# A change to a kernel

A Trainium2 kernel in raw Bass. Each change is traced through the code before it is run; then its result is given, and at the end why.

## The inputs

From the reference program:

~~~python
D_MODEL = 2048
BATCH = 1
SEQ = 256
DEPTH = 2
N_GROUPS = 4
GROUP_WIDTH = D_MODEL // N_GROUPS
HEAD_DIM = 64
N_HEADS = GROUP_WIDTH // HEAD_DIM
D_FF = ((8 * D_MODEL + 3 * 256 - 1) // (3 * 256)) * 256
RET_CHUNK = 128
HGRN_CHUNK = 32
MLSTM_CHUNK = 64
CONV_WIDTH = 4
ROPE_BASE = 10000.0
RWKV_W_LORA = 64
RWKV_A_LORA = 64
RWKV_V_LORA = 32
RWKV_G_LORA = 128
RWKV_DECAY_SCALE = 0.6065306597126334
RWKV_LN_EPS = 64e-5
NORM_EPS = 1e-6
RET_SPLIT = (GROUP_WIDTH,) * 4
HGRN_SPLIT = (GROUP_WIDTH,) * 4
MLSTM_SPLIT = (GROUP_WIDTH,) * 4 + (N_HEADS, N_HEADS)
RWKV_SPLIT = (GROUP_WIDTH,) * 3 + (RWKV_W_LORA, RWKV_A_LORA, RWKV_G_LORA)
GROUP_COLS = (sum(RET_SPLIT), sum(HGRN_SPLIT), sum(MLSTM_SPLIT), sum(RWKV_SPLIT))
N_IN = sum(GROUP_COLS)
DEPTH_2 = 1
A_HEADS = 16
A_HEAD_DIM = 64
A_KV_GROUPS = 4
A_REP = A_HEADS // A_KV_GROUPS
A_WIDTH = A_HEADS * A_HEAD_DIM
A_KV_WIDTH = A_KV_GROUPS * A_HEAD_DIM
CMP_BLOCK = 32
CMP_STRIDE = 16
CMP_HIDDEN = 4 * A_HEAD_DIM
def setup_inputs(seed=0):
    out = dict(first_inputs(seed))
    for name, value in second_inputs(seed + 1).items():
        if name != "x":
            out[name + "_2"] = value
    return out
def setup_inputs(seed=0):
    import zlib
    import numpy as np
    out = dict(_drawn_inputs(seed))
    spreads = {}
    factors = {'mlstm_conv_b': 3.406,
     'mlstm_i_bias': 8.0,
     'rwkv_k_k': 8.0,
     'rwkv_ln_b': 4.562,
     'b_ada_2': 8.0,
     'g_pre_2': 8.0,
     'g_post_2': 25.586,
     'pe_ck_2': 32.959,
     'pe_cv_2': 64.0}
    for name, (base, spread) in spreads.items():
        noise = np.random.default_rng([zlib.crc32(name.encode()), seed]).standard_normal(out[name].shape)
        drawn = base * np.exp(spread * noise) if base else spread * noise
        out[name] = jnp.asarray(drawn.astype(out[name].dtype))
    for name, factor in factors.items():
        out[name] = (out[name] * factor).astype(out[name].dtype)
    return out
~~~

## The kernel

This version passes the check below. Parts that the changes do not touch are left out, as marked.

~~~python
from contextlib import ExitStack
import numpy as np
import concourse.bass as bass
from concourse import mybir
F32 = mybir.dt.float32
F32R = mybir.dt.float32r
I32 = mybir.dt.int32
ALU = mybir.AluOpType
ACT = mybir.ActivationFunctionType
AX = mybir.AxisListType
P = 128
T = 256
D = 2048
KT = D // P
GW = 512
GT = GW // P
# ... lines 17 to 23 left out
RING = 4
BODY = 8
NEG = -1e30
EPS = 1e-6
LN_EPS = 64e-5
class Signal:
    def __init__(self, ctx, nc, name):
        self.sem = ctx.enter_context(nc.semaphore(name))
        self.base = 0
        self.seen = 0
    def up(self, times=1):
        self.seen += times
        return self.sem, 1
    def at(self, k):
        return self.sem, self.base + k
# ... lines 39 to 43 left out
def done(eng, ins, sig):
    ins.then_inc(*sig.up())
    eng.wait_ge(*sig.now())
class Core:
# ... lines 48 to 58 left out
        self.landed = [ctx.enter_context(nc.semaphore(f"slab_landed_{i}")) for i in range(RING)]
# ... lines 60 to 67 left out
        self.dve_step = self.sig("dve_step")
        self.pool_step = self.sig("pool_step")
    def sb(self, name, shape, dt=F32):
        return self.ctx.enter_context(self.nc.sbuf_tensor(name, shape, dt))
    def sig(self, name):
        if name not in self.signals:
            self.signals[name] = Signal(self.ctx, self.nc, name)
        return self.signals[name]
    def end(self):
        for s in self.signals.values():
            s.close()
class Load:
    def __init__(self, core, name):
        if name not in core.loads:
            core.loads[name] = [core.ctx.enter_context(core.nc.semaphore(name)), 0]
        self.rec = core.loads[name]
    def start(self, eng, dst, src):
        self.rec[1] += 16
        eng.dma_start(dst, src).then_inc(self.rec[0], 16)
    def all(self):
        return self.rec[0], self.rec[1]
class Stream:
    def __init__(self, core, total, turn):
        self.core = core
        self.turn = turn
        self.n_slabs = total
        self.slot = SK * CW
        self.prefetched = 0
        self.split = 0
        self.start = None
    def reached(self, eng, signal, g, i=None):
        eng.wait_ge(signal, self.start + g + 1 + (0 if i is None else i * self.turn))
    def landed(self, eng, g, i=None):
        n = self.start + g
        eng.wait_ge(self.core.landed[n % RING], 16 * (n // RING + 1) + (0 if i is None else i * (16 * self.turn // RING)))
    def place(self, sp, g, i=None):
        n = (self.start + g) % RING
        dst = self.core.ring[:, n, :]
        sp.dma_start(*self.ends(dst, g, i)).then_inc(self.core.landed[n], 16)
    def prefetch(self, sp, n=None):
        if self.start is None:
            self.start = self.core.slabs
        n = min(RING if n is None else n, self.n_slabs)
        for g in range(self.prefetched, n):
            self.place(sp, g)
        self.prefetched = max(self.prefetched, n)
    def load_slab(self, sp, g, i=None):
# ... lines 115 to 125 left out
    def high(self, act, g, i=None):
        core = self.core
        if g >= 2:
            self.reached(act, core.slab_used, g - 2, i)
        self.landed(act, g, i)
        at = slice(0, self.slot)
        core.nc.scalar.activation(core.w_hi[:, g % 2, at], core.ring[:, (self.start + g) % RING, at], ACT.Copy)\
            .then_inc(core.hi_ready, 1)
    def low(self, eng, g, i=None, ops=None):
        core = self.core
        self.reached(eng, core.hi_ready, g, i)
        at = slice(0, self.slot)
        (ops or core.nc.vector).tensor_tensor(core.w_lo[:, g % 2, at], core.ring[:, (self.start + g) % RING, at],
                                              core.w_hi[:, g % 2, at].bitcast(F32), ALU.subtract).then_inc(core.lo_ready, 1)
    def used(self, eng, g, i=None):
# ... lines 141 to 163 left out
class Linear(Stream):
    def __init__(self, core, mats, k, col0, cols, dst, kind="copy", func=ACT.Copy, src=None, x0=0, tail=None, row0=0, unrolled=False):
# ... lines 166 to 191 left out
    def ahead(self, eng, part, epilogue, after):
        split = dict(high=self.high, low=self.low)[part]
        for g in range(self.split, 2):
            split(eng, g)
        assert self.post is None or self.ahead_trips <= 0
        def step(g, i):
            if g + 2 < self.n_slabs:
# ... lines 199 to 204 stand in the diff
                if self.post is not None and part == "high" and q:
                    _, turn, _ = self.where(q - 1, i)
                    free = self.core.free[(q - 1) % 2]
                    eng.wait_ge(free.sem, free.base + turn + 2)
                    self.post.early_square(eng, q - 1)
# ... lines 210 to 222 left out
        at = q // self.m * CB + (0 if i is None else i * (self.body // self.m * CB))
# ... lines 224 to 228 left out
    def act_epilogue(self, act, q, i):
        core, nc = self.core, self.core.nc
        par, turn, at = self.where(q, i)
# ... lines 232 to 238 left out
        nc.scalar.activation(tmp, core.ps[:, CB * par:CB * par + n, T:2 * T], ACT.Copy).then_inc(core.cross_copied.sem, 1)
# ... lines 240 to 248 left out
    def dve_epilogue(self, dve, q, i):
        core, nc = self.core, self.core.nc
        par, turn, at = self.where(q, i)
# ... lines 252 to 263 left out
        elif self.kind in ("times", "plus"):
            dve.wait_ge(core.summed.sem, core.summed.base + q + 1 + trip)
            nc.vector.tensor_tensor(dst, self.src_tiles[:, bass.ds(at, n), :], tmp,
                                    ALU.mult if self.kind == "times" else ALU.add).then_inc(free.sem, 1)
        elif self.kind == "gate" and par == 1:
# ... lines 269 to 278 stand in the diff
            first_split, self.split = self.split, 2
# ... lines 280 to 285 stand in the diff
                load_trips = (self.n_chunks * slabs - RING) // BODY
                if load_trips > 0:
                    with sp.Fori(0, load_trips) as i:
                        for g in range(RING, RING + BODY):
                            self.load_slab(sp, g, i)
                for g in range(RING + max(load_trips, 0) * BODY, self.n_slabs):
# ... lines 292 to 294 left out
            def _(pe):
                def chunk(q, i):
                    par, turn, _ = self.where(q, i)
                    pe.wait_ge(core.free[par].sem, core.free[par].base + turn + 1)
                    for s in range(slabs):
                        g = q * slabs + s
                        self.reached(pe, core.lo_ready, g, i)
                        if lead is not None and q == 0:
                            pe.wait_ge(*lead.ready.at(s + 1))
                        for k in range(SK):
                            kk = s * SK + k
                            first, last = kk == 0, kk == self.kt - 1
# ... lines 307 to 319 left out
            def _(act):
                act.sem_inc(core.free[0].sem, 1)
                act.sem_inc(core.free[1].sem, 1)
                if lead is not None:
                    lead.act(act, self, first_split)
                self.ahead(act, "high", self.act_epilogue, after)
            @block.vector
            def _(dve):
                if lead is not None:
                    lead.dve(dve, self, first_split)
                self.ahead(dve, "low", self.dve_epilogue, after)
# ... lines 331 to 349 left out
    def __init__(self, core, w, k, pairs, x0=0, row0=0):
        self.w, self.pairs, self.x0, self.row0 = w, pairs, x0, row0
        self.ks = k // P // 2
        super().__init__(core, 2 * len(pairs), 0)
        self.slot = self.ks * self.PAIR
        self.pieces = [(g, c, part) for g in range(self.n_slabs) for c in range(self.tiles(g)) for part in range(2)]
# ... lines 356 to 364 left out
        self.after = after
        self.issued = dict(pe=0, act=0, sp=0, pool=0)
        self.begun = {"act": False, "sp": False, "pool": False}
        self.goal, self.planned, self.first_split = [], 0, self.split
# ... lines 369 to 386 left out
        first = not self.begun[name]
        self.begun[name] = True
# ... lines 389 to 416 left out
        _, dst, func = self.pairs[q]
# ... lines 418 to 437 left out
        ops = self.core.nc.gpsimd
# ... lines 439 to 470 left out
    def __init__(self, core, w, x, dst):
        self.w, self.x, self.dst = w, x, dst
        super().__init__(core, 2 * self.SLABS, 4)
# ... lines 474 to 487 left out
        at = slice(2 * (g % 4), 2 * (g % 4) + 2)
# ... lines 489 to 500 left out
    def run(self, after, post, pool, trig=None, ahead=RING):
# ... lines 502 to 588 left out
def split_stage(core, sources, add=None, x0=0):
    nc = core.nc
    high, summed = core.sig("x_high"), core.sig("normed")
    src = [x[:, n:n + 4, :] for x in sources for n in range(0, x.shape[1], 4)]
    with nc.Block() as block:
        @block.scalar
        def _(act):
            for q, x in enumerate(src):
                if add is not None:
                    act.wait_ge(*summed.at(q + 1))
                nc.scalar.activation(core.x_hi[:, x0 + 4 * q:x0 + 4 * q + 4, :], x, ACT.Copy).then_inc(*high.up())
        @block.vector
        def _(dve):
            if add is not None:
                for q, x in enumerate(src):
                    nc.vector.tensor_tensor(x, x, add[:, 4 * q:4 * q + 4, :], ALU.add).then_inc(*summed.up())
            for q, x in enumerate(src):
                dve.wait_ge(*high.at(q + 1))
                nc.vector.tensor_tensor(core.x_lo[:, x0 + 4 * q:x0 + 4 * q + 4, :], x, core.x_hi[:, x0 + 4 * q:x0 + 4 * q + 4, :].bitcast(F32),
                                        ALU.subtract)
    core.end()
LEVELS = 8
def constants():
    i = np.arange(P)
# ... lines 613 to 621 stand in the diff
            d, half = o % width, rot // 2
            if d < half:
                r[o + half, o] = -1
            elif d < rot:
# ... lines 626 to 629 left out
    c["rot_b"] = rotation(P, 32)
    for g in range(2):
        dup = (i[:, None] == g * HD + i[None, :] % HD).astype(np.float64)
# ... lines 633 to 639 stand in the diff
    c["ret_cos_sin"] = np.concatenate([np.cos(ang), np.sin(ang)], 1)
    lg = np.log1p(-np.exp2(-5.0 - np.arange(NH)))
    low = np.tile(t[None, :], (P, 1)) - i[:, None]
    causal = (low >= 0)
    dec = np.where(causal[None], np.exp(lg[:, None, None] * np.maximum(low, 0)[None]), 0) * HD ** -0.5
# ... lines 645 to 664 left out
    for tt in range(2):
# ... lines 666 to 683 left out
    at, n = {}, 0
    for k, v in c.items():
        at[k] = (n, v.shape[1])
        n += v.shape[1]
    return np.concatenate(list(c.values()), 1), at, sum(c[k].shape[1] for k in small), small
class Tiles:
    def __init__(self, ap):
        self.ap = ap
# ... lines 692 to 695 left out
    def flat(self, t0, n):
        return self.ap.rearrange("p a b -> p (a b)")[:, t0 * T:t0 * T + n]
N_ARENA = 68
P_AT, MIX_AT, S_AT = 0, 16, 32
LAYER_VECTORS = dict(norm_pre_mix=16, norm_post_mix=16, norm_pre_ffn=16, norm_post_ffn=16, hgrn_norm_w=4, mlstm_conv_w=32,
                     mlstm_conv_b=8, mlstm_norm_w=4, rwkv_mu=14, rwkv_w0=4, rwkv_a0=4, rwkv_k_k=4, rwkv_k_a=4, rwkv_r_k=4,
                     rwkv_ln_w=4, rwkv_ln_b=4, rwkv_v0=4, mlstm_i_bias=1, mlstm_f_bias=1, hgrn_lb_logits=4)
LAYER_N = sum(LAYER_VECTORS.values()) + 1
SECOND_VECTORS = dict(b_ada_2=48, g_pre_2=16, g_post_2=16, c_2=16)
SECOND_N = sum(SECOND_VECTORS.values())
def vector_columns(names):
    at, out = 0, {}
# ... lines 708 to 714 left out
        _, self.const_at, n_small, self.small = constants()
        self.consts = consts
# ... lines 717 to 720 left out
        self.par = self.sb("vectors", [P, 2, LAYER_N])
        self.par2 = self.sb("second_vectors", [P, SECOND_N + 48])
        self.bounds = self.sb("bounds", [P, 3, GT])
        self.chunk_w = self.sb("chunk_w", [P, 4, 4])
        self.cs = self.sb("small_consts", [P, n_small])
# ... lines 726 to 736 left out
    def flat(self, t0, n):
        assert n <= (N_ARENA - t0) * T
        return self.arena[:, :, :].rearrange("p a b -> p (a b)")[:, t0 * T:t0 * T + n]
# ... lines 740 to 747 left out
def root_mean(m, sums, out, n, eps=EPS):
    bias = m.const("eps")[:, 0:1] if eps == EPS else m.const("eps")[:, 1:2]
    return m.nc.scalar.activation(out, sums, ACT.Sqrt, bias=bias, scale=1.0 / n)
QUARTERS = [slice(4 * q, 4 * q + 4) for q in range(4)]
class Post:
    def __init__(self, m, src, weight, x, acc, sq, reloaded=None):
        self.m, self.src, self.weight, self.x, self.reloaded = m, src, weight, x, reloaded
        self.acc, self.sq = acc, sq
        self.squares, self.summed, self.scaled = m.sig("squares"), m.sig("early_summed"), m.sig("scaled")
    def early_square(self, act, q):
        if q == 2:
            act.wait_ge(*self.summed.at(1))
        to = self.acc if q == 0 else self.sq
        self.m.nc.scalar.activation(to, self.src[:, QUARTERS[q], :], ACT.Square).then_inc(*self.squares.up())
    def scale(self, act, q, squared=None):
        if squared is not None:
            act.wait_ge(*self.squares.at(squared))
        for k in range(4 * q, 4 * q + 4):
            x = self.src[:, k, :]
            ins = self.m.nc.scalar.activation(x, x, ACT.Copy, scale=self.weight[:, k:k + 1])
        ins.then_inc(*self.scaled.up())
# ... lines 769 to 776 left out
class Lead:
    def __init__(self, m, post, weight, x, shift=None, landed=None, ada=None):
        self.m, self.post, self.weight, self.x, self.shift, self.landed, self.ada = m, post, weight, x, shift, landed, ada
        self.inv = m.tmp[:, 1, 0:2, :]
        names = ("squares", "mean_sums", "root", "scaled", "added", "normed", "x_high", "x_ready", "ada_summed", "ada_scaled")
        (self.squares, self.sums, self.root, self.scaled, self.added, self.normed, self.high, self.ready, self.ada_summed,
         self.ada_scaled) = (m.sig(n) for n in names)
    def first(self):
# ... lines 785 to 787 left out
    def pe(self, pe):
        m, post, n = self.m, self.post, self.first()
        mm = m.nc.tensor.matmul
        def total(bank, tiles, first, last):
            for k, x in enumerate(tiles):
                ins = mm(m.ps[:, bank, 0:T], m.const("ones"), x, start=first and k == 0, stop=last and k == len(tiles) - 1)
            return ins
        def ada_part(part):
# ... lines 796 to 802 stand in the diff
            total(0, [post.x[:, k, :] for k in range(4)], False, True).then_inc(*self.sums.up())
        if self.ada is not None:
            ada_part(0)
        if self.weight is None:
            return
        for q in range(4):
            pe.wait_ge(*self.squares.at(n + q + 1))
            ins = total(1, [self.squared(q)[:, k, :] for k in range(4)], q == 0, q == 3)
        ins.then_inc(*self.sums.up())
        if self.ada is not None:
            ada_part(1)
    def act(self, act, stream, first_split):
        m, nc, post, n = self.m, self.m.nc, self.post, self.first()
        def square(q):
# ... lines 817 to 823 stand in the diff
                act.wait_ge(*self.ada_scaled.at(1))
            for k in range(4 * q, 4 * q + 4):
                ins = nc.scalar.activation(self.x[:, k, :], m.h[:, k, :], ACT.Copy, scale=self.weight[:, k:k + 1])
            ins.then_inc(*self.scaled.up())
        def high(q):
            at = QUARTERS[q]
            act.wait_ge(*self.normed.at(q + 1))
            if self.shift is None:
                ins = nc.scalar.activation(m.x_hi[:, at, :], self.x[:, at, :], ACT.Copy)
            else:
                for k in range(4 * q, 4 * q + 4):
                    ins = nc.scalar.activation(m.x_hi[:, k, :], self.x[:, k, :], ACT.Identity, bias=self.shift[:, k:k + 1])
            ins.then_inc(*self.high.up())
        if post is not None:
            nc.scalar.activation(post.x[:, 0:4, :], post.src[:, QUARTERS[3], :], ACT.Square).then_inc(*self.squares.up())
            post.scale(act, 2)
            post.scale(act, 3, 1)
            act.wait_ge(*self.sums.at(1))
            root_mean(m, m.ps[:, 0, 0:T], self.inv[:, 0, :], D).then_inc(*self.root.up())
            if stream is not None:
# ... lines 844 to 866 stand in the diff
        def ada_part(part):
            at = slice(24 * self.ada + 12 * part, 24 * self.ada + 12 * part + 12)
            dve.wait_ge(*self.ada_summed.at(part + 1))
            ins = nc.vector.tensor_tensor(ada[:, at], m.ps[:, 4 + part, 12 * part:12 * part + 12], m.second("b_ada_2")[:, at], ALU.add)
            if self.ada == 1:
                done(dve, ins, m.dve_step)
# ... lines 873 to 877 left out
        if post is not None:
            dve.wait_ge(*self.root.at(1))
            done(dve, nc.vector.reciprocal(self.inv[:, 0, :], self.inv[:, 0, :]), m.dve_step)
            for q, at in enumerate(QUARTERS):
                if q >= 2:
                    dve.wait_ge(*self.scaled.at(q - 1))
                x = post.src[:, at, :]
                done(dve, nc.vector.tensor_tensor(x, x, bcast(self.inv[:, 0, :], 4), ALU.mult), m.dve_step)
                if q == 0 and post.reloaded is not None:
                    dve.wait_ge(*post.reloaded.all())
# ... lines 888 to 894 left out
        def low(q):
            dve.wait_ge(*self.high.at(q + 1))
            if self.shift is None:
                at = QUARTERS[q]
                ins = nc.vector.tensor_tensor(m.x_lo[:, at, :], self.x[:, at, :], m.x_hi[:, at, :].bitcast(F32), ALU.subtract)
            else:
                for k in range(4 * q, 4 * q + 4):
                    ins = nc.vector.scalar_tensor_tensor(m.x_lo[:, k, :], self.x[:, k, :], self.shift[:, k:k + 1],
                                                         m.x_hi[:, k, :].bitcast(F32), ALU.add, ALU.subtract)
            ins.then_inc(*self.ready.up())
        def norm(q):
# ... lines 906 to 922 stand in the diff
            ada_part(1)
        low(3)
def head_norm_stage(m, o, dst, gate, weight=None, bias=None, bonus=None, eps=EPS, center=False, weave=Idle()):
    nc = m.nc
    sq = m.flat(S_AT, GT * T)
    inv = m.flat(S_AT + 4, GT * T)
# ... lines 929 to 931 left out
    with nc.Block() as block:
# ... lines 933 to 945 left out
        def _(sp):
            weave.sp(sp, 1)
        @block.gpsimd
        def _(pool):
            weave.pool(pool, 1)
        @block.scalar
        def _(act):
            if center:
                act.wait_ge(*centred.at(1))
            nc.scalar.activation(sq, of, ACT.Square).then_inc(*squares.up())
            weave.act(act, 0)
            act.wait_ge(*sums.at(1))
            root_mean(m, m.banks(0, 2), inv, HD, eps).then_inc(*root.up())
            weave.act(act, 1)
# ... lines 960 to 993 left out
    for tt in range(2):
# ... lines 995 to 1002 left out
    cs = m.flat(S_AT + 12, 2 * T)
# ... lines 1004 to 1007 left out
    rotated, scaled, qk_ready = m.sig("rotated"), m.sig("scaled"), m.sig("qk_ready")
# ... lines 1009 to 1012 left out
        def _(sp):
            tables.start(sp, cs, m.const_dram("ret_cos_sin"))
            tables.start(sp, decay, m.const_dram("ret_decay").rearrange("p (h n) -> p h n", h=NH))
            weave.sp(sp, GT + 1)
# ... lines 1017 to 1039 left out
        def _(pool):
            weave.pool(pool, GT + 1)
        @block.scalar
        def _(act):
            nc.scalar.activation(g, g, ACT.Silu)
            act.wait_ge(*v_turned.at(1))
            nc.scalar.activation(vt, m.ps[:, 4:6, :], ACT.Copy).then_inc(*v_ready.up())
            weave.act(act, GT)
            act.wait_ge(*o_done.at(GT))
            nc.scalar.activation(q, m.banks(0, 2).rearrange("p (a b) -> p a b", b=T), ACT.Copy)
            weave.act(act, GT + 1)
# ... lines 1051 to 1069 left out
    done(act, m.nc.scalar.activation(out, out, ACT.Exp, scale=-1.0), m.act_step)
    m.nc.scalar.activation(out, out, ACT.Ln, bias=1.0).then_inc(*log_part.up())
# ... lines 1072 to 1085 left out
    at = m.tmp[:, 0, 0, 0:2 * NH].rearrange("p (a b) -> p a b", a=2)
# ... lines 1087 to 1091 left out
    biased, log_part, den_ready = m.sig("gates_biased"), m.sig("log_part"), m.sig("den_ready")
# ... lines 1093 to 1095 left out
    ones = m.const("ones")
    with nc.Block() as block:
        @block.sync
        def _(sp):
            moved.start(sp, log_f, m.tmp[NH:2 * NH, 1, 0, :])
            tables.start(sp, mask, m.const_dram("mlstm_mask"))
            weave.sp(sp, GT + 3)
# ... lines 1103 to 1140 left out
        def _(pool):
            weave.pool(pool, GT + 3)
# ... lines 1143 to 1181 left out
            done(dve, nc.vector.tensor_tensor_scan(cum, m.const("ones")[0:NH, 0:1].broadcast_to([NH, T]), log_f, 0.0,
                                                   ALU.mult, ALU.add), step)
# ... lines 1184 to 1228 left out
    log_part, odds_ready = m.sig("log_part"), m.sig("odds_ready")
# ... lines 1230 to 1238 left out
        def _(sp):
            tables.start(sp, levels, m.const_dram("hgrn_levels").rearrange("p (l t) -> p l t", l=LEVELS))
            weave.sp(sp, HGRN_STEPS - 1)
        @block.gpsimd
        def _(pool):
            weave.pool(pool, HGRN_STEPS - 1)
# ... lines 1245 to 1342 left out
                    last = nc.vector.tensor_scalar(f[:, j, :], f[:, j, :], par["log_odds"][:, j:j + 1], None, ALU.add)
# ... lines 1344 to 1347 left out
                    last = nc.vector.tensor_scalar(f[:, j, :], f[:, j, :], par["log_lb"][:, j:j + 1], None, ALU.add)
                done(dve, last, step)
            for j in range(GT):
                last = nc.vector.tensor_tensor_scan(ls[:, j, :], m.const("ones")[:, 0:1].broadcast_to([P, T]), f[:, j, :], 0.0,
                                                    ALU.mult, ALU.add)
# ... lines 1353 to 1393 left out
def rwkv_inputs_stage(m, par, w, first, weave, stored=None):
# ... lines 1395 to 1407 left out
    shifted, lora_in, lora_out, gates = m.sig("shifted"), m.sig("lora_in"), m.sig("lora_out"), m.sig("lora_gates")
    v_mix, kk_raw, squares, sums, root = m.sig("v_mix"), m.sig("kk_raw"), m.sig("squares"), m.sig("mean_sums"), m.sig("root")
    bounded = m.sig("variance")
    bonus_in, bonus_sum, cum_ready, exps = m.sig("bonus_in"), m.sig("bonus_sum"), m.sig("cum_ready"), m.sig("decay_ready")
    def tile(b, j):
        return m.ps[:, b + j // 2, j % 2 * T:j % 2 * T + T]
# ... lines 1414 to 1425 left out
        def _(pool):
            weave.pool(pool, 6)
# ... lines 1428 to 1573 left out
        hh, tt = divmod(x, 2)
# ... lines 1575 to 1579 left out
        def _(sp):
            for n, name in enumerate(("low8", "up8", "low_off", "up_strict")):
                tables.start(sp, masks[:, n, :], m.const_dram(name))
            for n, name in enumerate(("up_incl", "up_incl_neg")):
                tables.start(sp, incl[:, 4 + n, :], m.const_dram(name))
            weave.sp(sp, SOLVE_STEPS - 1)
        @block.gpsimd
        def _(pool):
            weave.pool(pool, SOLVE_STEPS - 1)
# ... lines 1589 to 1600 left out
            def at(bank, x):
                return m.ps[:, bank, x * CHUNK:(x + 1) * CHUNK]
# ... lines 1603 to 1656 left out
        def _(act):
            for n, x in enumerate((vt, kht, nbt, kdt)):
                act.wait_ge(*turned.at(n + 1))
                nc.scalar.activation(x, m.ps[:, 2 * n % 6:2 * n % 6 + 2, :], ACT.Copy, scale=-1.0 if n == 2 else 1.0)\
                    .then_inc(*token_major.up())
            weave.act(act, SOLVE_STEPS - 1)
# ... lines 1663 to 1712 left out
def rwkv_output_stage(m, weave):
    nc = m.nc
    rd, kh, bh = m.a(P_AT, GT), m.a(P_AT + 4, GT), m.a(S_AT + 12, GT)
    vt, kht, nbt, _ = m.token_major()
# ... lines 1717 to 1723 left out
    low = m.flat(P_AT + 12, 1024).rearrange("p (q x n) -> p q x n", q=2, n=P)
# ... lines 1725 to 1729 left out
    with nc.Block() as block:
# ... lines 1731 to 1816 left out
        def _(sp):
            weave.sp(sp, OUTPUT_STEPS - 1)
        @block.gpsimd
        def _(pool):
            weave.pool(pool, OUTPUT_STEPS - 1)
        @block.scalar
        def _(act):
            weave.act(act, 0)
            act.wait_ge(*turned.at(1))
            nc.scalar.activation(xt, m.banks(4, 2).rearrange("p (a b) -> p a b", b=T), ACT.Copy).then_inc(*x_ready.up())
            weave.act(act, OUTPUT_STEPS - 2)
            act.wait_ge(*o_done.at(GT))
            nc.scalar.activation(rd, m.banks(4, 2).rearrange("p (a b) -> p a b", b=T), ACT.Copy)
            weave.act(act, OUTPUT_STEPS - 1)
        @block.vector
        def _(dve):
# ... lines 1833 to 1859 left out
            for j in range(GT):
# ... lines 1861 to 1863 left out
                for q in range(2):
                    last = tt_(by_head(low[:, q, :, :]), m.ps[:, 2 * q:2 * q + 2, 0:T].rearrange("p h (t n) -> p h t n", n=P),
# ... lines 1866 to 1891 stand in the diff
            done(dve, tt(e[:, 1, :], e[:, 1, :], inv, ALU.mult), step)
# ... lines 1893 to 1902 stand in the diff
               [2, 1, 1, 1, 1, 1, 1, 1, 1], [2, 64])
# ... lines 1904 to 1916 stand in the diff
    for l in range(2):
        first = l == 0
        rwk = following
        hgrn = Woven(m, a["w_in"][l], D, column_pairs(starts[1], there.each(0, 16)))
# ... lines 1921 to 1924 left out
        gate_up = Linear(m, [a["w_ffn_gate"][l], a["w_ffn_up"][l]], D, 0, DFF, m.a(0, FT), "gate")
        down = Down(m, a["w_ffn_down"][l], m.a(0, FT), m.a(FT, KT))
# ... lines 1927 to 1933 stand in the diff
        def reload(sp):
# ... lines 1935 to 1941 stand in the diff
            small.update({n: a["rwkv_" + n][0] for n in ("v_down", "v_up")})
        hgrn.plan(RWKV_SHARES[0])
        rwkv_inputs_stage(m, {n: vec(l, "rwkv_" + n) for n in ("mu", "w0", "a0", "k_k", "k_a", "r_k", "v0")}, small, first, hgrn,
                          None if first else stored)
        hgrn.plan(RWKV_SHARES[1])
# ... lines 1947 to 1974 left out
        post = Post(m, m.a(P_AT, 16), vec(l, "norm_post_mix"), m.a(MIX_AT, KT), m.a(60, 4), m.a(64, 4), reloaded)
        out_ret.run(gate_up, moves=reload, post=post)
        lead = Lead(m, post, vec(l, "norm_pre_ffn"), m.a(MIX_AT, KT))
        ada_program, ada_move = ada_products(m, a["w_ada_2"][0], l, lead.ready.at(4))
        gate_up.run(down, pool=ada_program, lead=lead)
        following = rwkv_projection(m, a, 1) if first else after
        post = Post(m, m.a(FT, KT), vec(l, "norm_post_ffn"), m.a(0, KT), m.a(20, 4), m.a(24, 4))
        if first:
            down.run(following, post, ada_move)
            lead = Lead(m, post, vec(1, "norm_pre_mix"), m.a(0, KT), ada=0)
        else:
            ada = m.second("ada")
            trig = Trig(m, a["positions_2"])
            def beside(pool):
                ada_move(pool)
                trig.pool(pool)
            down.run(following, post, beside, trig)
            lead = Lead(m, post, ada[:, 16:32], m.a(0, KT), shift=ada[:, 0:16], ada=1)
    return lead
G4 = 4
NCMP = 15
BR = ("ks", "kw")
class Trig:
    def __init__(self, m, positions):
        self.m, self.positions = m, positions
        self.ang, self.n, self.mag = m.tmp[:, 0, 0:2, :], m.tmp[:, 0, 2:4, :], m.tmp[:, 1, 0:2, :]
        self.pos, self.freq = m.tmp[:, 1, 2, :], m.tmp[:, 1, 3, 0:2]
        self.load = Load(m, "tables_landed")
        self.reduced = m.sig("shifted")
# ... lines 2004 to 2006 left out
    def pool(self, pool):
        m, ang, n, mag = self.m, self.ang, self.n, self.mag
        ts, tt, step = m.nc.gpsimd.tensor_scalar, m.nc.gpsimd.tensor_tensor, m.pool_step
# ... lines 2010 to 2014 left out
        pool.wait_ge(*self.load.all())
# ... lines 2016 to 2025 left out
    def act(self, act):
        trig = self.m.v_first[:, :, :].rearrange("p (b c) t -> p b c t", b=2)
        act.wait_ge(*self.reduced.at(1))
        done(act, self.m.nc.scalar.activation(self.mag, self.ang, ACT.Abs), self.m.act_step)
        self.m.nc.scalar.activation(trig[:, :, 1, :], self.ang, ACT.Sin)
        done(act, self.m.nc.scalar.activation(trig[:, :, 0, :], self.mag, ACT.Sin, scale=-1.0, bias=self.m.const("eps")[:, 2:3]), self.m.act_step)
def ada_tile(m, k):
    return m.flat(60, 2048)[:, k * P:k * P + P] if k < 16 else m.spare[:, k // 2 - 8, k % 2 * P:k % 2 * P + P]
def ada_products(m, w, half, begun):
# ... lines 2035 to 2038 left out
    landed = [Load(m, f"ada_weights_landed_{n}") for n in range(2)]
    step = m.pool_step
# ... lines 2041 to 2043 left out
    def program(pool):
# ... lines 2045 to 2049 left out
        pool.wait_ge(*begun)
# ... lines 2051 to 2104 left out
        def _(pool):
            weave.pool(pool, 3)
# ... lines 2107 to 2175 left out
    rotated, scaled, ready = m.sig("rotated"), m.sig("scaled"), m.sig("qk_ready")
# ... lines 2177 to 2206 left out
        def _(sp):
            weave.sp(sp, len(jobs))
        @block.gpsimd
        def _(pool):
            weave.pool(pool, len(jobs))
# ... lines 2212 to 2239 left out
def attention_stage(m, units, masks, scale, s_at, pt_at, weave, cmp=None):
# ... lines 2241 to 2244 left out
    small = m.tmp[:, 0, 0, :]
    scores, read, tops, exps, probs, turned, stored, o_done, o_read = (
        m.sig(n) for n in ("scores", "scores_read", "row_max", "exps", "weights", "v_turned", "v_ready", "o_done", "o_read"))
# ... lines 2248 to 2257 left out
    with nc.Block() as block:
        @block.sync
        def _(sp):
            for dst, src in masks["loads"]:
                load.start(sp, dst, src)
            weave.sp(sp, 3 * len(units))
        @block.gpsimd
        def _(pool):
            weave.pool(pool, 3 * len(units))
        @block.tensor
        def _(pe):
            def score(u):
                tt, items, _, _ = units[u]
                L = (tt + 1) * P
# ... lines 2272 to 2281 left out
            for u, (tt, items, outs, _) in enumerate(units):
                L = (tt + 1) * P
# ... lines 2284 to 2317 left out
        def _(act):
            def finish(u):
                weave.act(act, 3 * u)
                tt, _, _, dst = units[u]
                L = (tt + 1) * P
# ... lines 2323 to 2336 left out
            for u, (tt, items, _, _) in enumerate(units):
                L = (tt + 1) * P
# ... lines 2339 to 2353 left out
        def _(dve):
            step = m.dve_step
            dve.wait_ge(*load.all())
            def first(u):
                tt, items, _, _ = units[u]
                L = (tt + 1) * P
# ... lines 2360 to 2375 left out
            def second(u):
                tt, items, _, _ = units[u]
                L = (tt + 1) * P
# ... lines 2379 to 2406 left out
        def _(dve):
            nc.vector.tensor_tensor(dst, dst, x, ALU.add)
# ... lines 2409 to 2433 left out
    qkv.run(beside_a, pool=fetch, moves=store, lead=lead)
# ... lines 2435 to 2450 left out
        for tt in range(2):
# ... lines 2452 to 2460 left out
    add = [masks[:, tt * T:(tt + 1) * T] for tt in range(2)]
    def cmp_scores(u, hh):
        j, tt, r = u // 2, u % 2, slice(HD * hh, HD * hh + HD)
        return m.arena[r, j, tt * P:(tt + 1) * P], kcd[r, j // 2 * NCMP:(j // 2 + 1) * NCMP]
    beside_a.plan(ATTENTION_A_SHARES[2])
    attention_stage(m, units, dict(add=add, loads=[(x, m.const_dram(f"{n}{tt}")) for n, xs in (("causal", add), ("cmp", cmask))
                                                   for tt, x in enumerate(xs)]),
                    HD ** -0.5, 36, 44, beside_a,
                    dict(scores=cmp_scores, values=lambda u: vc[:, u // 4 * HD:(u // 4 + 1) * HD], mask=cmask, gates=gates))
# ... lines 2470 to 2479 left out
        for tt in range(2):
# ... lines 2481 to 2485 left out
    attention_stage(m, units, dict(add=addb, loads=[(addb[tt], m.const_dram(f"dilated{tt}")) for tt in range(2)]),
                    P ** -0.5, 16, 24, beside_b)
# ... lines 2488 to 2504 left out
def last_stage(m, lead, out_stored, result):
    with m.nc.Block() as block:
        @block.sync
        def _(sp):
            for q, at in enumerate(QUARTERS):
                sp.wait_ge(*lead.added.at(q + 1))
                out_stored.start(sp, result[:, at, :], m.h[:, at, :])
            sp.wait_ge(*out_stored.all())
        @block.tensor
        def _(pe):
            lead.pe(pe)
        @block.scalar
        def _(act):
            lead.act(act, None, 1)
        @block.vector
        def _(dve):
            lead.dve(dve, None, 1)
# ... lines 2522 to 2536 left out
def feature_major(x):
    return np.ascontiguousarray(x.T.reshape(-1, P, x.shape[0]).transpose(1, 0, 2))
# ... lines 2539 to 2560 stand in the diff
    from concourse.bass_utils import run_bass_kernel_spmd
    nc = bacc.Bacc("TRN2", target_bir_lowering=False, num_devices=1)
    arrays = {name: np.asarray(inputs[name]) for name in IN_PLACE}
    arrays["x"] = feature_major(np.asarray(inputs["x"])[0])
    arrays["layer_vectors"] = np.stack([pack(inputs, LAYER_VECTORS, layer) for layer in range(2)], 1)
# ... lines 2566 to 2570 left out
    aps = {k: nc.dram_tensor(f"in_{k}", v.shape, mybir.dt.from_np(v.dtype), kind="ExternalInput").ap() for k, v in arrays.items()}
    out = nc.dram_tensor("out", (P, KT, T), F32, kind="ExternalOutput").ap()
    aps["stream"] = nc.dram_tensor("stream", (P, KT, T), F32, kind="Internal").ap()
# ... lines 2574 to 2577 left out
~~~

## The check

Each version is built for the chip and then run in the instruction-level simulator with its race detector on. The run must end, and the outputs must be finite and agree with the reference within bounds. A version can fail by a data race, a semaphore race, a deadlock, NaN or inf, wrong values, a read of memory that it has not written, or a refusal by the build. The simulator fills memory that was never written with NaN and refuses most reads of bytes that still belong to an earlier tile.

## Change 1, to the kernel above

~~~diff
--- before.py
+++ after.py
@@ -199,6 +199,8 @@
                 split(eng, g + 2, i)
             elif g == self.n_slabs - 2:
                 self.split_next(eng, part, after)
+            if self.beside is not None and i is None:
+                self.beside(eng, part, self.n_slabs - 1 - g)
             if g % self.slabs == self.slabs - 1:
                 q = g // self.slabs
                 epilogue(eng, q, i)
@@ -269,10 +271,10 @@
             dve.wait_ge(core.summed.sem, core.summed.base + q + 1 + trip)
             dve.wait_ge(core.free[0].sem, core.free[0].base + turn + 2)
             nc.vector.tensor_tensor(dst, core.tmp[:, 0, 0:n, :], tmp, ALU.mult).then_inc(free.sem, 1)
-    def run(self, after=None, ahead=RING, pool=None, moves=None, lead=None, post=None):
+    def run(self, after=None, ahead=RING, pool=None, moves=None, lead=None, post=None, inputs=None, beside=None):
         core, nc = self.core, self.core.nc
         slabs, trips = self.slabs, self.trips
-        self.post = post
+        self.post, self.beside = post, beside
         self.begin(after)
         if lead is not None:
             assert self.split < 2 and self.n_slabs > 2
@@ -280,6 +282,8 @@
         with nc.Block() as block:
             @block.sync
             def _(sp):
+                if inputs is not None:
+                    inputs(sp)
                 self.prefetch(sp)
                 if moves is not None:
                     moves(sp)
@@ -613,9 +617,10 @@
     t = np.arange(T)
     head = i // HD
     c = {}
+    c["ones"] = np.ones((P, P))
+    c["eps"] = np.tile(np.array([[EPS, LN_EPS, np.pi / 2, 0.0]]), (P, 1))
     c["ident"] = np.eye(P)
     c["head_ones"] = (head[:, None] == head[None, :])
-    c["ones"] = np.ones((P, P))
     def rotation(width, rot):
         r = np.zeros((P, P))
         for o in range(P):
@@ -633,7 +638,6 @@
         c[f"dup{g}"] = dup
         c[f"rot_dup{g}"] = dup @ rotation(HD, 16)
     c["eye_pair"] = (i[:, None] % HD == np.arange(HD)[None, :])
-    c["eps"] = np.tile(np.array([[EPS, LN_EPS, np.pi / 2]]), (P, 1))
     small = list(c)
     inv = (10000.0 ** (-np.arange(HD // 2, dtype=np.float32) / np.float32(HD // 2))).astype(np.float32)
     ang = (t.astype(np.float32)[None, :] * inv[i % (HD // 2)][:, None]).astype(np.float32)
@@ -796,7 +800,9 @@
             for k in range(12 * part, 12 * part + 12):
                 ins = mm(m.ps[:, 4 + part, k:k + 1], ada_tile(m, k), m.const("ones")[:, 0:1], start=True, stop=True)
             ins.then_inc(*self.ada_summed.up())
-        if post is not None:
+        if post is None:
+            pe.wait_ge(*self.landed["ones"].all())
+        else:
             total(0, [post.acc[:, 0, :]], True, False)
             total(0, [post.sq[:, k, :] for k in range(4)], False, False)
             pe.wait_ge(*self.squares.at(1))
@@ -817,7 +823,7 @@
             if post is not None:
                 act.wait_ge(*self.added.at(q + 1))
             else:
-                act.wait_ge(*self.landed[q].all())
+                act.wait_ge(*self.landed["x"][q].all())
             nc.scalar.activation(self.squared(q), m.h[:, QUARTERS[q], :], ACT.Square).then_inc(*self.squares.up())
         def scale(q):
             if self.ada == 1 and q == 0:
@@ -844,23 +850,28 @@
                 stream.high(act, 1)
         if self.weight is None:
             return
-        square(0)
-        scale(0)
-        square(1)
-        scale(1)
-        square(2)
-        square(3)
-        scale(2)
+        for q in range(4):
+            square(q)
+            if post is not None and q < 2:
+                scale(q)
+        if post is None:
+            stream.high(act, 0)
+            act.wait_ge(*self.landed["ones"].all())
+        else:
+            scale(2)
         act.wait_ge(*self.sums.at(n + 1))
         root_mean(m, m.ps[:, 1, 0:T], self.inv[:, 1, :], D).then_inc(*self.root.up())
-        scale(3)
-        if first_split == 0:
-            stream.high(act, 0)
-        high(0)
         if post is None:
             stream.high(act, 1)
-        for q in range(1, 4):
+        else:
+            scale(3)
+            if first_split == 0:
+                stream.high(act, 0)
+        for q in range(4):
             high(q)
+    def pool(self, pool, stream):
+        for g in range(2):
+            stream.low(pool, g, ops=self.m.nc.gpsimd)
     def dve(self, dve, stream, first_split):
         m, nc, post, n = self.m, self.m.nc, self.post, self.first()
         ada = m.second("ada")
@@ -906,17 +917,22 @@
             dve.wait_ge(*self.scaled.at(2 * n + q + 1))
             x = self.x[:, QUARTERS[q], :]
             nc.vector.tensor_tensor(x, x, bcast(self.inv[:, 1, :], 4), ALU.mult).then_inc(*self.normed.up())
+        if post is None:
+            dve.wait_ge(*self.landed["vectors"].all())
+            for q in range(4):
+                dve.wait_ge(*self.landed["x"][q].all())
+                for k in range(4 * q, 4 * q + 4):
+                    ins = nc.vector.tensor_scalar(self.x[:, k, :], m.h[:, k, :], self.weight[:, k:k + 1], None, ALU.mult)
+                ins.then_inc(*self.scaled.up())
         dve.wait_ge(*self.root.at(n + 1))
         done(dve, nc.vector.reciprocal(self.inv[:, 1, :], self.inv[:, 1, :]), m.dve_step)
         norm(0)
-        if first_split == 0:
+        if post is not None and first_split == 0:
             stream.low(dve, 0)
         norm(1)
         low(0)
         norm(2)
         low(1)
-        if post is None:
-            stream.low(dve, 1)
         norm(3)
         low(2)
         if self.ada is not None:
@@ -1866,26 +1882,30 @@
                                mask4(incl[q]), ALU.mult)
                 last.then_inc(*evacuated.up())
     m.end()
-def lower_bounds_stage(m, logits, one_less, log_odds, log_lb):
-    nc = m.nc
-    t = m.flat(S_AT, 8 * GT).rearrange("p (a b) -> p a b", b=GT)
-    e, top, s, inv, lb = t[:, 0:2, :], t[:, 2, :], t[:, 3, :], t[:, 4, :], t[:, 5, :]
-    shifted, exps, bounds, logs = m.sig("shifted"), m.sig("decay_ready"), m.sig("lora_in"), m.sig("log_part")
-    with nc.Block() as block:
-        @block.scalar
-        def _(act):
-            act.wait_ge(*shifted.at(1))
-            nc.scalar.activation(e, e, ACT.Exp).then_inc(*exps.up())
-            act.wait_ge(*bounds.at(1))
-            nc.scalar.activation(log_odds, one_less, ACT.Ln)
-            nc.scalar.activation(log_lb, s, ACT.Ln).then_inc(*logs.up())
-        @block.vector
-        def _(dve):
-            tt, step = nc.vector.tensor_tensor, m.dve_step
+class Bounds:
+    def __init__(self, m, logits, one_less, log_odds, log_lb):
+        self.m, self.logits, self.one_less, self.log_odds, self.log_lb = m, logits, one_less, log_odds, log_lb
+        t = m.flat(S_AT, 8 * GT).rearrange("p (a b) -> p a b", b=GT)
+        self.e, self.top, self.s, self.inv, self.lb = t[:, 0:2, :], t[:, 2, :], t[:, 3, :], t[:, 4, :], t[:, 5, :]
+        self.shifted, self.exps, self.bounds, self.logs = m.sig("shifted"), m.sig("decay_ready"), m.sig("lora_in"), m.sig("log_part")
+    def act(self, act, left):
+        fn, e = self.m.nc.scalar.activation, self.e
+        if left == 5:
+            act.wait_ge(*self.shifted.at(1))
+            fn(e, e, ACT.Exp).then_inc(*self.exps.up())
+        elif left == 3:
+            act.wait_ge(*self.bounds.at(1))
+            fn(self.log_odds, self.one_less, ACT.Ln)
+            fn(self.log_lb, self.s, ACT.Ln).then_inc(*self.logs.up())
+    def dve(self, dve, left):
+        nc, step = self.m.nc, self.m.dve_step
+        tt, e, top, s, inv, lb, logits = nc.vector.tensor_tensor, self.e, self.top, self.s, self.inv, self.lb, self.logits
+        if left == 6:
             done(dve, tt(top, logits[0], logits[1], ALU.max), step)
             tt(e[:, 0, :], logits[0], top, ALU.subtract)
-            done(dve, tt(e[:, 1, :], logits[1], top, ALU.subtract), shifted)
-            dve.wait_ge(*exps.at(1))
+            tt(e[:, 1, :], logits[1], top, ALU.subtract).then_inc(*self.shifted.up())
+        elif left == 4:
+            dve.wait_ge(*self.exps.at(1))
             done(dve, tt(s, e[:, 0, :], e[:, 1, :], ALU.add), step)
             done(dve, nc.vector.reciprocal(inv, s), step)
             tt(e[:, 0, :], e[:, 0, :], inv, ALU.mult)
@@ -1893,10 +1913,12 @@
             done(dve, tt(lb, e[:, 0, :], e[:, 1, :], ALU.add), step)
             done(dve, tt(lb, lb, e[:, 0, :], ALU.subtract), step)
             nc.vector.tensor_scalar(s, lb, 2.0 ** -63, None, ALU.max)
-            done(dve, nc.vector.tensor_scalar(one_less, lb, -1.0, 1.0, ALU.mult, ALU.add), bounds)
-            dve.wait_ge(*logs.at(1))
-            tt(log_odds, log_odds, log_lb, ALU.subtract)
-    m.end()
+            nc.vector.tensor_scalar(self.one_less, lb, -1.0, 1.0, ALU.mult, ALU.add).then_inc(*self.bounds.up())
+        elif left == 2:
+            dve.wait_ge(*self.logs.at(1))
+            tt(self.log_odds, self.log_odds, self.log_lb, ALU.subtract)
+    def __call__(self, eng, part, left):
+        (self.act if part == "high" else self.dve)(eng, left)
 def rwkv_projection(m, a, layer):
     return Linear(m, [a["w_in"][layer]], D, 6160, 1792, m.a(P_AT, 14))
 RWKV_SHARES = ([0, 8, 3, 2, 4, 8, 3], [2] + [1, 1, 0, 0, 0, 0, 0, 1, 0, 0, 0, 0, 0, 1, 0, 1, 0, 1, 0, 1] * (GT // 2),
@@ -1904,13 +1926,13 @@
 HGRN_SHARES = ([4] * 5 + [2, 1, 1, 1, 3] * GT + [0], [3, 68])
 MLSTM_SHARES = ([6, 2, 7] + [6] * GT + [2], [2, 64])
 RETENTION_SHARES = ([8] + [8] * GT + [3], [3, 64])
-def first_block(m, a, after, landed, following, late):
+def first_block(m, a, after, landed, following, inputs):
     col = vector_columns(LAYER_VECTORS)
     def vec(layer, name):
         o, n = col[name]
         return m.par[:, layer, o:o + n]
     one_less, log_odds, log_lb = (m.bounds[:, n, :] for n in range(3))
-    lower_bounds_stage(m, [vec(0, "hgrn_lb_logits"), vec(1, "hgrn_lb_logits")], one_less, log_odds, log_lb)
+    bounds = Bounds(m, [vec(0, "hgrn_lb_logits"), vec(1, "hgrn_lb_logits")], one_less, log_odds, log_lb)
     starts = (0, 2048, 4096, 6160)
     here, there = Tiles(m.a(P_AT, 16)), Tiles(m.h[:, :, :])
     stored, reloaded = Load(m, "stream_stored"), Load(m, "stream_reloaded")
@@ -1927,7 +1949,8 @@
         stream = a["x"] if first else a["stream"]
         def store(sp):
             if first:
-                sp.wait_ge(*late.all())
+                sp.wait_ge(*landed["consts"].all())
+                sp.wait_ge(*landed["second"].all())
             else:
                 sp.wait_ge(*lead.added.at(4))
                 stored.start(sp, stream, m.h[:, :, :])
@@ -1935,7 +1958,10 @@
             reloaded.start(sp, m.h[:, :, :], stream)
         if first:
             lead = Lead(m, None, vec(0, "norm_pre_mix"), m.a(P_AT + 16, KT), landed=landed)
-        rwk.run(hgrn, moves=store, lead=lead)
+        if first:
+            rwk.run(hgrn, moves=store, lead=lead, inputs=inputs, beside=bounds, pool=lambda pool: lead.pool(pool, rwk))
+        else:
+            rwk.run(hgrn, moves=store, lead=lead)
         hgrn.begin_weave(mls)
         small = {n: a["rwkv_" + n][l] for n in ("w_up", "a_up", "g_up")}
         if not first:
@@ -2539,22 +2565,23 @@
 def program(nc, a, out):
     with ExitStack() as ctx:
         m = Model(nc, ctx, a["consts"])
-        inputs_landed, out_stored = Load(m, "inputs_landed"), Load(m, "out_stored")
-        late = Load(m, "second_vectors_landed")
-        landed = [Load(m, f"x_landed_{q}") for q in range(4)]
+        out_stored = Load(m, "out_stored")
+        landed = {n: Load(m, f"{n}_landed") for n in ("ones", "vectors", "consts", "second")}
+        landed["x"] = [Load(m, f"x_landed_{q}") for q in range(4)]
         rwkv = rwkv_projection(m, a, 0)
-        with nc.Block() as block:
-            @block.sync
-            def _(sp):
-                inputs_landed.start(sp, m.par[:, :, 0:LAYER_N - 1], a["layer_vectors"])
-                inputs_landed.start(sp, m.cs[:, :], a["consts"][:, 0:sum(m.const_at[k][1] for k in m.small)])
-                for q, at in enumerate(QUARTERS):
-                    landed[q].start(sp, m.h[:, at, :], a["x"][:, at, :])
-                rwkv.prefetch(sp)
-                late.start(sp, m.par2[:, 0:SECOND_N], a["second_vectors"])
-                sp.wait_ge(*inputs_landed.all())
+        n_small = sum(m.const_at[k][1] for k in m.small)
+        begun = m.const_at["eps"][0] + m.const_at["eps"][1]
+        def inputs(sp):
+            landed["ones"].start(sp, m.cs[:, 0:begun], a["consts"][:, 0:begun])
+            for q, at in enumerate(QUARTERS):
+                landed["x"][q].start(sp, m.h[:, at, :], a["x"][:, at, :])
+            landed["vectors"].start(sp, m.par[:, :, 0:LAYER_N - 1], a["layer_vectors"])
+            rwkv.prefetch(sp, 2)
+            landed["consts"].start(sp, m.cs[:, begun:n_small], a["consts"][:, begun:n_small])
+            rwkv.prefetch(sp)
+            landed["second"].start(sp, m.par2[:, 0:SECOND_N], a["second_vectors"])
         qkv = second_projection(m, a)
-        lead = first_block(m, a, qkv, landed, rwkv, late)
+        lead = first_block(m, a, qkv, landed, rwkv, inputs)
         second_block(m, a, qkv, lead, out_stored, out)
 def kernel(**inputs):
     import concourse.bacc as bacc
~~~

### Trace

1. The hunks in order:
 - `ahead` calls `beside(eng, part, left)` on unrolled steps.
 - `run` takes `inputs` and `beside`, and SP issues `inputs(sp)` first.
 - `constants` puts `ones` and `eps` at the front, with `eps` now four columns wide.
 - `Lead.pe` waits for `landed["ones"]` when `post is None`.
 - `Lead.act` is reordered, and its `landed` lookup becomes `landed["x"][q]`.
 - The new `Lead.pool` runs `stream.low` for slabs 0 and 1 on GpSimd, which touches `w_lo[0]`, `w_lo[1]` and `lo_ready`.
 - `Lead.dve` scales `x` itself and drops `stream.low` for the first lead.
 - `lower_bounds_stage` becomes `Bounds`, on arena tile 32 and four shared signals.
 - `store` waits for `consts` and `second`. The first `rwk.run` gets the new arguments.
 - `program` loses its opening block and its `inputs_landed` wait.

2. Constants. `ones` takes columns 0 to 127 and `eps` 128 to 131, so `begun = 132`. The first load covers `cs[:, 0:132]` and the second covers `[132:n_small]`, so the two do not overlap. PE waits for `landed["ones"]` before `total(1, ...)`. ACT waits for it before `root_mean`, whose bias lies in column 128. These two reads are closed by those waits.

3. Vectors. The removed `sp.wait_ge(*inputs_landed.all())` used to protect `m.par`. In the first lead the weight is now read by `nc.vector.tensor_scalar(... self.weight[:, k:k + 1] ...)`, after `dve.wait_ge(*self.landed["vectors"].all())`. `Bounds.dve` reads the logits later on the same engine, so the same wait covers it. `Bounds.act` reads only `e`, `one_less` and `s`, behind `shifted` and `bounds`. The remaining constants and the second vectors are awaited by SP in `store`, inside this block.

4. `x` and `scaled`. Does DVE read `m.h` before it lands? `dve.wait_ge(*self.landed["x"][q].all())` stands before each quarter. ACT squares the same bytes, but both accesses are reads. ACT no longer calls `scale(q)` when `post is None`, so the four `scaled` increments come from DVE alone. `norm(q)` waits for them at `2 * n + q + 1`. The body of `first()` is not printed.

5. Slab prefetch. `rwkv.prefetch(sp, 2)` places slabs 0 and 1, and the second call places 2 and 3. The call in `run` then covers an empty range. Each ring slot keeps its own semaphore, with 16 for the first landing, so the count holds.

6. `Bounds` hand-offs, with `left` counted down:
 - DVE at 6 raises `shifted`, and ACT at 5 waits for it.
 - ACT raises `exps`, and DVE at 4 waits for it.
 - DVE raises `bounds`, and ACT at 3 waits for it.
 - ACT raises `logs`, and DVE at 2 waits for it.

 DVE at step g needs `hi_ready` for slab g + 2, which ACT issues before its own `beside` call of that step. No cycle appears. Whether steps with `left` 6 to 2 are all unrolled depends on `trips`, whose lines are left out.

7. The moved slab split. ACT runs `stream.high(act, 0)`, then `stream.high(act, 1)` after `root_mean`, so `hi_ready` reaches 1 and 2 (with `start` 0). Pool runs `low(0)` after `hi_ready >= 1` and `low(1)` after `hi_ready >= 2`. Each is a `tensor_tensor` with SBUF operands, legal for GpSimd, and each increments `lo_ready`. `self.split` is 2, so `ahead` on DVE starts with step 0, which issues `split(eng, 2)`, that is `low(2)`. It increments the same `lo_ready`.

8. The question is whether `low(2)` on DVE can increment before `low(1)` on Pool. What must precede `low(2)`:
 - `low(2)` waits only for `hi_ready >= 3`.
 - `high(2)` waits for slab 2 landed and `reached(act, core.slab_used, 0)`, that is `slab_used >= 1`.
 - PE's use of slab 0 needs `lo_ready >= 1`, supplied by Pool's `low(0)`, and `lead.ready.at(1)`.

 DVE's own lead work waits for root, `scaled`, `normed` and `x_high`, none of which Pool raises. Nothing in this chain includes Pool's `low(1)`.

9. The counts on such a schedule. After `low(0)`, `lo_ready` is 1. PE uses slab 0, `slab_used` becomes 1, ACT runs `high(2)` and `hi_ready` becomes 3. DVE runs `low(2)` into `w_lo[0]` and `lo_ready` becomes 2. Pool's `low(1)` may still be running. PE's slab 1 wait, `reached(pe, core.lo_ready, 1, i)`, asks for 2 and passes, although slab 1's low part in `w_lo[1]` is unfinished. The same value can therefore be reached by `low(0) + low(1)` or by `low(0) + low(2)`.

10. Does another printed wait order them? `high(3)` waits for slab 1 used, but it comes after the wait in question. `low(2)` does not wait for `lo_ready`. A block boundary would join Pool and DVE, but both work inside the same `run` block here. Before the change, `low(0)`, `low(1)` and `low(2)` were all issued on DVE, so one strictly ordered queue made the increments. The Trainium skill, in its architecture page, says that engines have their own instruction streams and synchronise only through semaphores, so Pool and DVE have no order from program text. The suspicion stands.

11. How likely is the bad order in time? ACT still has four `high(q)` calls of the lead between `high(1)` and `high(2)`, and PE must multiply slab 0. Pool thus normally finishes `low(1)` first. The numbers would then be right, but the order is not established by any wait, and a race detector judges the order rather than the luck of the schedule.

12. Other leads. With `post` set, ACT does `scale(3)`, an optional `stream.high(act, 0)`, then `high(0..3)`, as before, and DVE keeps `stream.low(dve, 0)`. No Pool split runs there. That path closes.

13. Weighing. The reads moved ahead of the old opening wait have each gained a wait of their own, and the `Bounds` chain closes on the printed lines. The remaining fault is `lo_ready`, incremented by Pool and DVE without order, with PE's wait for 2 open to either. It would be met at slab 1 of the first projection. The unordered read of `w_lo[1]` is its consequence, so the semaphore race ranks first. The forecast is a semaphore race, with the doubt that a schedule-bound checker would let it through.

Verdict before the run: it fails with a semaphore race (chance of passing: 24 in 100).

### Result

The version failed with a semaphore race.

~~~text
SemaphoreRace: DVE (I-751) increments semaphore 108:slab_low_ready from 2 to 3 and is not ordered after SP (I-74)'s wait for it >= 2, which can be met by Pool (I-815) (incremented it to 2) and also by this update: on hardware the wait may pass after either.
~~~

## Trying a fix

Steps 8 to 10 found it: Pool's I-815 is `low(1)`, DVE's I-751 is `low(2)`, both on `slab_low_ready`; the message names SP's wait for 2, likely in `load_slab`, instead of PE's. Before `low(2)`, DVE must wait for Pool's second increment; that orders both waiters at once.

~~~diff
--- before.py
+++ after.py
@@ -934,4 +934,6 @@
         norm(2)
         low(1)
+        if post is None:
+            stream.reached(dve, stream.core.lo_ready, 1)
         norm(3)
         low(2)
~~~

DVE now passes `lo_ready` 2 before its own first increment, so a wait for 1 or 2 counts only Pool's updates and the third comes after them. Pool needs only `hi_ready` 2, which ACT raises without waiting for `normed`, so no cycle appears. The remaining risk is a hidden second fault: `squared(q)` is not printed, and DVE now scales `x` while ACT squares. The printed lines favour a pass. Chance of passing: 85 in 100.

The patched version passed the check.

The run confirms that one DVE wait, reached through the existing `lo_ready`, closes the race with the split left on Pool; the patched version was not run on a chip. The patch cures the fault and keeps the whole change. It stands earlier than needed: `norm(3)`, `low(2)` and `low(3)` of the lead now also wait for Pool's second slab, an overlap given up. Placing SP's wait in `load_slab` was a guess at left-out lines. The risk raised over `squared(q)` did not show.

## Why change 1 failed

A wait for a count is safe from an increment ordered after the wait, or after the increments it counted. Before the change every `low` of this stream was issued on DVE, whose queue the Trainium skill's PSUM page calls strict FIFO, so the counts came in slab order.

A chip could be harmed. If DVE overtakes, PE may read an unfinished `w_lo` half, or SP, if its wait is the one in `load_slab`, may overwrite ring bytes Pool still reads (not run); usual timing may hide it.

The trace in hindsight. The forecast before the change was run was right, and by the real cause: steps 8 and 9 decided it.

Step 8 is false in one clause: "DVE's own lead work waits for root, `scaled`, `normed` and `x_high`". DVE raises `normed` in `norm(q)`; ACT's `high(q)` waits for it.

Steps 9 and 13 are not false about PE's wait for 2, which has the same count and looks equally open (not run), but they missed the waiter that the message names, SP's wait for 2.

Step 4 rested on the unprinted `first()`, step 6 on unprinted `trips`. The patched version keeps the `Bounds` code and the new input waits, and its pass settles those doubts in the simulator only.

To carry over. When some of a stream's steps move to another engine but keep incrementing the same counting semaphore, check for every waiter, the slot-refilling DMA queue included, that each increment which its wait does not count is ordered after that wait, or after the increments that the wait counts.
